# A change to a kernel

A Trainium2 kernel in raw Bass. Each change is traced through the code before it is run; then its result is given, and at the end why.

## The inputs

From the reference program:

~~~python
D_MODEL = 1024
BATCH = 1
SEQ = 1024
DEPTH = 1
D_MIX = D_MODEL
GLA_HEADS = 4
GLA_DV = (D_MIX // 2) // GLA_HEADS
GLA_DK = GLA_DV // 2
GLA_RANK = 16
GLA_GATE_NORMALIZER = 16.0
GLA_CHUNK = 64
ATT_Q_HEADS = 8
ATT_KV_HEADS = 2
ATT_HEAD_DIM = (D_MIX // 2) // ATT_Q_HEADS
ATT_WINDOW = 128
ATT_BLOCK = 128
ROT_DIM = ATT_HEAD_DIM // 4
ROPE_THETA = 500000.0
N_EXPERTS = 32
TOP_K = 4
D_FF = D_MODEL
SWIGLU_LIMIT = 7.0
SWIGLU_ALPHA = 1.702
MOE_BLOCK = 128
NORM_EPS = 1e-6
NEG_INF = -1e30
IN_SPLITS = (GLA_HEADS * GLA_DK, GLA_HEADS * GLA_DK, GLA_HEADS * GLA_DV, GLA_HEADS * GLA_DV, 2 * GLA_RANK, ATT_Q_HEADS * ATT_HEAD_DIM, ATT_KV_HEADS * ATT_HEAD_DIM, ATT_KV_HEADS * ATT_HEAD_DIM)
D_IN = sum(IN_SPLITS)
D_MIX_OUT = GLA_HEADS * GLA_DV + ATT_Q_HEADS * ATT_HEAD_DIM
kernel_name = 'hybrid_gla_swa_moe_block'
_drawn_inputs = setup_inputs
def setup_inputs(seed: int = 0) -> dict:
    key = jax.random.key(seed)
    ks = jax.random.split(key, 24)
    f32 = jnp.float32
    L, D = DEPTH, D_MODEL
    gk_w = GLA_HEADS * GLA_DK
    def nrm(k, shape, scale):
        return jax.random.normal(k, shape, f32) * scale
    return {
        'x': nrm(ks[0], (BATCH, SEQ, D), 1.0),
        'c': nrm(ks[1], (BATCH, D), 1.0),
        'w_ada': nrm(ks[2], (L, D, 6 * D), D ** -0.5),
        'b_ada': nrm(ks[3], (L, 6 * D), 0.02),
        'g_pre_mix': 1.0 + nrm(ks[4], (L, D), 0.02),
        'g_post_mix': 1.0 + nrm(ks[5], (L, D), 0.02),
        'w_in': nrm(ks[6], (L, D, D_IN), D ** -0.5),
        'w_gk_fwd': nrm(ks[7], (L, GLA_RANK, gk_w), GLA_RANK ** -0.5),
        'b_gk_fwd': nrm(ks[8], (L, gk_w), 0.1),
        'w_gk_bwd': nrm(ks[9], (L, GLA_RANK, gk_w), GLA_RANK ** -0.5),
        'b_gk_bwd': nrm(ks[10], (L, gk_w), 0.1),
        'g_gla_out': 1.0 + nrm(ks[11], (L, GLA_DV), 0.02),
        'attn_sink': nrm(ks[12], (L, ATT_Q_HEADS), 1.0),
        'w_out': nrm(ks[13], (L, D_MIX_OUT, D), D_MIX_OUT ** -0.5),
        'g_pre_ffn': 1.0 + nrm(ks[14], (L, D), 0.02),
        'g_post_ffn': 1.0 + nrm(ks[15], (L, D), 0.02),
        'w_router': nrm(ks[16], (L, D, N_EXPERTS), D ** -0.5),
        'b_router': nrm(ks[17], (L, N_EXPERTS), 0.01),
        'w_gate_up': nrm(ks[18], (L, N_EXPERTS, D, 2 * D_FF), D ** -0.5),
        'b_gate_up': nrm(ks[19], (L, N_EXPERTS, 2 * D_FF), 0.01),
        'w_down': nrm(ks[20], (L, N_EXPERTS, D_FF, D), D_FF ** -0.5),
        'b_down': nrm(ks[21], (L, N_EXPERTS, D), 0.01),
    }
def setup_inputs(seed=0):
    import zlib
    import numpy as np
    out = dict(_drawn_inputs(seed))
    spreads = {}
    factors = {'attn_sink': 8.0, 'g_post_ffn': 5.922, 'b_gate_up': 8.0, 'b_down': 8.0}
    for name, (base, spread) in spreads.items():
        noise = np.random.default_rng([zlib.crc32(name.encode()), seed]).standard_normal(out[name].shape)
        drawn = base * np.exp(spread * noise) if base else spread * noise
        out[name] = __import__('jax').numpy.asarray(drawn.astype(out[name].dtype))
    for name, factor in factors.items():
        out[name] = (out[name] * factor).astype(out[name].dtype)
    return out
~~~

## The kernel

This version passes the check below. Parts that the changes do not touch are left out, as marked.

~~~python
from contextlib import ExitStack
import numpy as np
import concourse.bass as bass
from concourse import mybir
P = 128
D = 1024
SEQ = 1024
NT = SEQ // P
KD = D // P
HEADS, DK, DV, RANK = 4, 64, 128, 16
CHUNK = 64
NCH = SEQ // CHUNK
QH, KVH, HD = 8, 2, 64
ROT = HD // 4
HALF = ROT // 2
THETA = 500000.0
NE, TOPK, FF = 32, 4, 1024
BLK = P
MAXB = SEQ * TOPK // BLK + NE
NS, RING = 3 * KD, 4
EPS = 1e-6
LIMIT, ALPHA = 7.0, 1.702
NEG = -1e30
# ... lines 24 to 27 left out
ALU = mybir.AluOpType
ACT = mybir.ActivationFunctionType
AX = mybir.AxisListType
C_Q, C_K, C_V, C_G, C_LR, C_AQ, C_AK = 0, 256, 512, 1024, 1536, 1568, 2080
def rotary_table():
    inv = (np.float32(THETA) ** (np.float32(-2.0) * np.arange(HALF, dtype=np.float32) / np.float32(ROT))).astype(np.float32)
    ang = (np.arange(SEQ, dtype=np.float32)[:, None] * inv[None, :]).astype(np.float32)
    t = np.stack([np.cos(ang), np.sin(ang)]).astype(np.float32)
    return np.ascontiguousarray(t.reshape(2, NT, P, HALF).transpose(2, 0, 1, 3).reshape(P, 2 * NT * HALF))
def block_kernel(nc, x, c, w_ada, b_ada, g_pre_mix, g_post_mix, w_in, w_gk_fwd, b_gk_fwd, w_gk_bwd, b_gk_bwd,
# ... lines 38 to 40 left out
    with ctx:
        def sb(name, shape, dt=F32):
            return ctx.enter_context(nc.sbuf_tensor(name, shape, dt))
        def sem(name):
            return ctx.enter_context(nc.semaphore(name))
        ctx.enter_context(nc.allow_non_contiguous_dma(reason="small index and vector loads"))
        h2_dram = nc.dram_tensor("h2_rows", [SEQ, D], F32, kind="Internal").ap()
        tok_dram = nc.dram_tensor("slot_token", [(MAXB + 1) * BLK, 1], I32, kind="Internal").ap()
        x1_dram = nc.dram_tensor("x1_rows", [SEQ, D], F32, kind="Internal").ap()
        mod_dram = nc.dram_tensor("mod_rows", [1, 4 * D], F32, kind="Internal").ap()
        y_dram = nc.dram_tensor("expert_rows", [MAXB * BLK, D], F32, kind="Internal").ap()
        rot_dram = nc.inline_tensor(rotary_table(), name="rotary_table")
        rot_dram = rot_dram.ap() if hasattr(rot_dram, "ap") else rot_dram
        W = sb("W", [P, 24576])
        R = sb("R", [P, 12288])
        Q = sb("Q", [P, 12288], F32R)
        hT = W[:, 0:8192].rearrange("p (k s) -> p k s", k=KD)
        ada_ring = W[:, 8192:16384].rearrange("p (r n) -> p r n", r=4)
        AQ = W[:, 8192:12288].rearrange("p (t n) -> p t n", t=NT)
        AKV = W[:, 12288:14336].rearrange("p (t n) -> p t n", t=NT)
        LR = W[0:RANK, 14336:16384].rearrange("p (b s) -> p b s", b=2)
        win_ring = W[:, 16384:24576].rearrange("p (r k n) -> p r k n", r=2, k=KD)
        GI = W[:, 16384:24576].rearrange("p (a s) -> p a s", a=8)
        wout_sb = W[:, 16384:24576].rearrange("p (k n) -> p k n", k=KD)
        O = W[:, 0:4096].rearrange("p (t n) -> p t n", t=NT)
        QKT = R[:, 0:4096].rearrange("p (a s) -> p a s", a=4)
        V = R[:, 4096:8192].rearrange("p (t n) -> p t n", t=NT)
        GG = R[:, 8192:12288].rearrange("p (t n) -> p t n", t=NT)
# ... lines 69 to 72 left out
        OT = R[:, 0:8192].rearrange("p (k s) -> p k s", k=KD)
        kT = R[:, 0:1024]
        qT = R[:, 1024:2048].rearrange("p (b n) -> p b n", b=2)
        SC = W[:, 4096:7168].rearrange("p (b j n) -> p b j n", b=2, j=4)
        xn2 = R[:, 8192:10240].rearrange("p (b d) -> p b d", b=2)
        h2T = R[:, 10240:11264].rearrange("p (k s) -> p k s", k=KD)
        WH = Q[:, 0:4096].rearrange("p (k n) -> p k n", k=KD)
        WL = Q[:, 4096:8192].rearrange("p (k n) -> p k n", k=KD)
        HH = Q[:, 8192:10240].rearrange("p (b k s) -> p b k s", b=2, k=KD)
        HL = Q[:, 10240:12288].rearrange("p (b k s) -> p b k s", b=2, k=KD)
# ... lines 83 to 86 left out
        XG = R[:, 0:1024]
# ... lines 88 to 91 left out
        AB = R[:, 1024:2048].rearrange("p (h n) -> p h n", h=2)
        YS = R[:, 2048:3072]
        BI = R[:, 3072:5120].rearrange("p (h a n) -> p h a n", h=2, a=2)
        GU = R[:, 5120:6144].rearrange("p (a n) -> p a n", a=2)
        GS, US = GU[:, 0, :], GU[:, 1, :]
        SG = R[:, 6144:6656]
        DG = R[:, 7168:9216].rearrange("p (j n) -> p j n", n=P)
        YR = W[:, 0:16384].rearrange("p (r n) -> p r n", r=16)
        FO = R[:, 0:4096].rearrange("p (r n) -> p r n", r=4)
        MODR = R[:, 8192:12288].rearrange("p (j n) -> p j n", j=4)
        GP1, S2, SH2 = (W[:, 5120 + j * D:5120 + (j + 1) * D] for j in range(3))
        GP2 = R[:, 11264:12288]
        XI = [W[:, 20480 + t * D:20480 + (t + 1) * D] for t in range(4)] + [R[:, 2048 + t * D:2048 + (t + 1) * D] for t in range(2)]
        X1 = W[:, 8192:16384].rearrange("p (t d) -> p t d", t=NT)
        XR = W[:, 16384:24576].rearrange("p (t d) -> p t d", t=NT)
# ... lines 107 to 117 left out
        bgT = sb("bgT", [P, 4])
        wgk = sb("wgk", [RANK, 2, 256])
        wlr = sb("wlr", [P, KD, 2 * RANK])
        wrt = sb("wrt", [P, KD, NE])
# ... lines 122 to 129 left out
        KS = W[:, 5120:5376].rearrange("p (b n) -> p b n", b=2)
        ST = W[:, 5376:5888].rearrange("p (b h n) -> p b h n", b=2, h=2)
        S = W[:, 5888:6144].rearrange("p (h n) -> p h n", h=2)
        am = sb("am", [P, 2, 6, 4])
        LG = W[:, 3584:3840].rearrange("p (t e) -> p t e", t=NT)
        M8 = sb("M8", [P, NT, 8])
        I8 = sb("I8", [P, NT, 8], U32)
        IF = sb("IF", [P, NT, TOPK])
        GT8 = sb("GT8", [P, NT, TOPK])
        gsum = sb("gsum", [P, 2, NT])
        OH = W[:, 2048:3072].rearrange("p (t k e) -> p t k e", t=NT, k=TOPK)
        OM = R[:, 11264:12288].rearrange("p (t k e) -> p t k e", t=NT, k=TOPK)
        MK = W[:, 3072:3328].rearrange("p (t e) -> p t e", t=NT)
        GM = W[:, 3840:4096].rearrange("p (t e) -> p t e", t=NT)
        GMT = R[0:NE, 10240:11264].rearrange("p (t e) -> p t e", t=NT)
        PO = W[:, 3328:3584].rearrange("p (t e) -> p t e", t=NT)
        cn = sb("cn", [P, 4, NE])
        iot = sb("iot", [P, 64])
        SL = sb("SL", [P, NT, TOPK])
        SLI = sb("SLI", [P, NT * TOPK], I32)
        TI = sb("TI", [P, NT], I32)
        EB = sb("EB", [1, MAXB])
        EBI = sb("EBI", [1, MAXB], I32)
        CEI = sb("CEI", [1, 2 * NE], I32)
        ZI = sb("ZI", [P, MAXB + 1], I32)
        IX = sb("IX", [P, 1], I32)
        bdn = R[0:NE, 9216:10240]
        PTv = [W[:, 7168:7552], W[:, 7552:7936]]
        SQ = sb("SQ", [P, D], mybir.dt.bfloat16)
        XS = W[:, 4096:5120]
        osq = R[:, 2048:2560].rearrange("p (h n) -> p h n", h=HEADS)
        OMX = W[0:1, 0:MAXB * NE]
        PS = ctx.enter_context(nc.psum_tensor("PS", [P, 8, 512], F32))
# ... lines 163 to 199 left out
        gg_done = sem("gg_done")
        z_ps = sem("z_ps")
        z_rd = sem("z_rd")
        z_exp = sem("z_exp")
        z_ln = sem("z_ln")
# ... lines 205 to 284 left out
        N_SMALL = 12
        HEAD_ORDER = (0, 2, 1, 3)
        N_FILL = 16 * (MAXB - NE) // NT
        GJ = 12 + NT
# ... lines 289 to 291 left out
        def _(sp):
            small = 0
            def load(dst, src):
                nonlocal small
                sp.dma_start(dst, src).then_inc(small_in, 16)
                small += 1
            load(cvec[:, :], c.rearrange("a (k p) -> (a k) p", p=P))
            load(bgk[0:2, :], b_gk_fwd.rearrange("a (k p) -> (a k) p", p=P))
            load(bgk[2:4, :], b_gk_bwd.rearrange("a (k p) -> (a k) p", p=P))
            load(wgk[:, 0, :], w_gk_fwd[0])
            load(wgk[:, 1, :], w_gk_bwd[0])
            load(wrt[:, :, :], w_router[0].rearrange("(k p) e -> p k e", p=P))
            load(rot[:, :, :, :].rearrange("p a t f -> p (a t f)"), rot_dram)
# ... lines 305 to 313 left out
            def ada(j):
                n, k = divmod(j, KD)
                if j >= 4:
                    sp.wait_ge(ada_used, j - 3)
                sp.dma_start(ada_ring[:, j % 4, :], w_ada[0, k * P:(k + 1) * P, n * 2048:(n + 1) * 2048]).then_inc(ada_in[j % 4], 16)
            def project(g):
                _, c0, n, slot = groups[g]
                if g >= 2:
                    sp.wait_ge(pj_ps, (8, 20, 28)[g - 2])
                sp.dma_start(win_ring[:, slot, :, 0:n], w_in[0, :, c0:c0 + n].rearrange("(k p) n -> p k n", p=P)).then_inc(win_in[slot], 16)
# ... lines 324 to 360 left out
                def gate_up(g):
                    h, k0 = g // 2, 4 * (g % 2)
                    for a_ in range(2):
                        c0 = a_ * FF + h * 512
                        sp.dma_start(raw[:, 4 * g:4 * g + 4, a_ * 512:(a_ + 1) * 512],
                                     w_gate_up[0, bass.ds(e, 1), k0 * P:(k0 + 4) * P, c0:c0 + 512].rearrange("a (k p) n -> p (a k) n", p=P)).then_inc(w_piece[g], 16)
                def biases():
                    for h in range(2):
                        sp.dma_start(BI[:, h, :, :], b_gate_up[0, bass.ds(e, 1), :].rearrange("o (a h n) -> o h a n", a=2, h=2)[:, h, :, :]
                                     .broadcast_to([P, 2, 512])).then_inc(bi_in, 16)
                def down(g):
                    sp.dma_start(raw[:, 16 + 4 * g:20 + 4 * g, :],
                                 w_down[0, bass.ds(e, 1), g * 512:(g + 1) * 512, :].rearrange("a (k p) n -> p (a k) n", p=P)).then_inc(w_piece[4 + g], 16)
# ... lines 374 to 412 left out
        def _(pl):
            n = 0
            def link(ins):
                nonlocal n
                n += 1
                ins.then_inc(pool, 1)
                pl.wait_ge(pool, n)
            def hold():
                pl.tensor_tensor(held[:, 0:1], mhalf[:, 0:1], mhalf[:, 1:2], ALU.mult).then_inc(held_done, 1)
            def rstd(dst, dim, ready):
                link(pl.tensor_scalar(dst, dst, 1.0 / dim, EPS, ALU.mult, ALU.add))
                pl.tensor_tensor(dst, dst, mhalf[:, 0:dst.shape[1]], ALU.pow).then_inc(ready, 1)
# ... lines 425 to 446 left out
            link(pl.affine_select(out=amask[:, 2, :], in_=amask[:, 2, :], compare_op=ALU.is_ge, fill=NEG, base=0,
                                  pattern=[[-1, P]], channel_multiplier=1))
            link(pl.iota(iot[:, :], pattern=[[1, 64]], base=0, channel_multiplier=0, allow_small_or_imprecise_dtypes=True))
            link(pl.iota(TI[:, :], pattern=[[P, NT]], base=0, channel_multiplier=1))
            pl.nop().then_inc(const_done, 1)
# ... lines 452 to 485 left out
            def final_rstd(t):
                pl.wait_ge(f_ssq, t + 1)
                rstd(st[:, 40 + t:41 + t], D, f_rstd)
# ... lines 489 to 502 left out
        def _(pe):
            def tr(dst, src, n=P):
                return pe.transpose(dst, src, ident[0:n, 0:n])
            pe.wait_ge(const_done, 1)
            pe.wait_ge(small_in, 16 * N_SMALL)
            tr(PS[:, 0, 0:KD], cvec[:, :], KD)
            tr(PS[:, 0, 16:20], bgk[:, :], 4).then_inc(vec_T, 1)
            def modulation(n):
                if n % 4 == 0:
                    pe.wait_ge(ada_used, 8 * (n // 4) + 8)
                if n >= 2:
                    pe.wait_ge(mod_ready, n - 1)
                pe.matmul(PS[:, 6 + n % 2, :], ones[:, :], acc[n // 4][:, (n % 4) * 512:(n % 4 + 1) * 512], start=True, stop=True).then_inc(mod_ps, 1)
            for n in range(4):
                modulation(n)
            for t in range(NT):
                pe.wait_ge(h_row, t + 1)
                if t >= 2:
                    pe.wait_ge(h_ready, 2 * (t - 1))
                for k in range(KD):
                    m = tr(PS[:, 2 * (t % 2) + k // 4, (k % 4) * P:(k % 4 + 1) * P], xn[:, t % 2, k * P:(k + 1) * P])
                    if k % 4 == 3:
                        m.then_inc(h_tps, 1)
            j = 0
            def freed(q):
                if GJ <= q < GJ + NT:
                    pe.wait_ge(gg_done, q - GJ + 1)
                else:
                    pe.wait_ge(pj_ev, q + 1 - (NT if q >= GJ else 0))
            def bank():
                nonlocal j
                if j >= 6:
                    freed(j - 6)
                j += 1
                return (j - 1) % 6
            pe.wait_ge(h_ready, 2 * NT)
            for g, (what, c0, n, slot) in enumerate(groups):
                if g == 1:
                    for n_ in range(4, 12):
                        modulation(n_)
                    pe.wait_ge(mod_ready, 12)
                if what == "qk":
                    pe.wait_ge(win_in[slot], 16)
                    for a in range(4):
                        for s in range(2):
                            b = bank()
                            for k in range(KD):
                                m = pe.matmul(PS[:, b, :], win_ring[:, slot, k, a * P:(a + 1) * P], hT[:, k, s * 512:(s + 1) * 512],
                                              start=(k == 0), stop=(k == KD - 1))
                            m.then_inc(pj_ps, 1)
                    for d in range(2):
                        for s in range(2):
                            b = bank()
                            for k in range(KD):
                                m = pe.matmul(PS[0:RANK, b, :], wlr[:, k, d * RANK:(d + 1) * RANK], hT[:, k, s * 512:(s + 1) * 512],
                                              start=(k == 0), stop=(k == KD - 1))
                            m.then_inc(pj_ps, 1)
                else:
                    for t in range(NT):
                        q = NT * (g - 1) + t
                        b = bank()
                        pe.wait_ge(hl_done, q + 1)
                        for k in range(KD):
                            if t == 0:
                                pe.wait_ge(wl_done, NT * (g - 1) + k + 1)
                            for step, (rows, piece) in enumerate(((HH, WH), (HH, WL), (HL, WH))):
                                m = pe.matmul(PS[:, b, 0:n], rows[:, q % 2, k, :], piece[:, k, 0:n],
                                              start=(k == 0 and step == 0), stop=(k == KD - 1 and step == 2))
                        m.then_inc(pj_ps, 1)
            freed(j - 1)
            def gate_logits(u, s):
                p, d = divmod(u, 2)
                if u or s:
                    pe.wait_ge(z_rd, 2 * u + s)
                pe.matmul(PS[:, 7, :], wgk[:, d, p * P:(p + 1) * P], LR[:, d, s * 512:(s + 1) * 512],
                          start=True, stop=True).then_inc(z_ps, 1)
            gate_logits(0, 0)
            gate_logits(0, 1)
            for u in range(4):
                p, d = divmod(u, 2)
                pe.wait_ge(gi_ready, u + 1)
                def first(i):
                    t = i if d == 0 else NT - 1 - i
                    n = 8 * u + i
                    ts = slice(t * P, (t + 1) * P)
                    if n:
                        pe.wait_ge(gl_ksr, n)
                        pe.wait_ge(gl_str, n)
                    tr(PS[:, 0, 0:P], GI[:, 3, ts]).then_inc(gl_ks, 1)
                    for h in range(2):
                        hs = slice(64 * h, 64 * h + 64)
                        m = pe.matmul(PS[:, 1 + h, 0:P], GI[hs, 1, ts], GI[hs, 0, ts], start=True, stop=True)
                    m.then_inc(gl_st, 1)
                first(0)
                for i in range(NT):
                    t = i if d == 0 else NT - 1 - i
                    n = 8 * u + i
                    order = (0, 1) if d == 0 else (1, 0)
                    if n:
                        pe.wait_ge(gl_ev, n)
                        pe.wait_ge(gl_s, 2 * n + u + (1 if i else 0))
                    pe.wait_ge(gl_ksr, n + 1)
                    for q, ch in enumerate(order):
                        cs = slice(64 * ch, 64 * ch + 64)
                        for h in range(2):
                            m = pe.matmul(PS[64 * h:64 * h + 64, 5 + ch, 0:P], KS[cs, n % 2, 64 * h:64 * h + 64],
                                          V[cs, t, (2 * p + h) * DV:(2 * p + h + 1) * DV], start=True, stop=True)
                        m.then_inc(gl_u, 1)
                    pe.wait_ge(gl_str, n + 1)
                    for h in range(2):
                        m = pe.matmul(PS[:, 3 + h, 0:P], ST[:, n % 2, h, :], V[:, t, (2 * p + h) * DV:(2 * p + h + 1) * DV],
                                      start=True, stop=False, skip_group_check=True)
                    m.then_inc(gl_in, 1)
                    if i + 1 < NT:
                        first(i + 1)
                    for q, ch in enumerate(order):
                        cs = slice(64 * ch, 64 * ch + 64)
                        pe.wait_ge(gl_s, 2 * n + u + 1 + q)
                        for h in range(2):
                            hs = slice(64 * h, 64 * h + 64)
                            m = pe.matmul(PS[cs, 3 + h, 0:P], GI[hs, 2, t * P + 64 * ch:t * P + 64 * ch + 64],
                                          S[hs, q, :], start=False, stop=True, skip_group_check=True)
                        m.then_inc(gl_o if q else gl_i, 1)
                    if u < 3 and i < 2:
                        gate_logits(u + 1, i)
            pe.wait_ge(gl_ev, 32)
            pe.wait_ge(rot_ready, 1)
# ... lines 630 to 634 left out
            def queries(t):
                if t:
                    pe.wait_ge(at_pr, 8 * t - 5)
                for cc in range(4):
                    m = tr(PS[:, 4, cc * P:(cc + 1) * P], AQ[:, t, cc * P:(cc + 1) * P])
                m.then_inc(at_T, 1)
            def scores(w):
                t, s = divmod(w, 2)
                lo, hi = max(0, t - 1), min(NT, t + 2)
                pe.wait_ge(at_Tr, 3 + t)
                for j in range(4):
                    cc, g = 2 * s + j // 2, j % 2
                    gs = slice(64 * g, 64 * g + 64)
                    if w:
                        pe.wait_ge(at_sr, 4 * w + j - 3)
                    pe.matmul(PS[:, j, 0:(hi - lo) * P], qT[gs, t % 2, cc * P:(cc + 1) * P], kT[gs, lo * P:hi * P],
                              start=True, stop=True).then_inc(at_s, 1)
            def products(w):
                t, s = divmod(w, 2)
                lo, hi = max(0, t - 1), min(NT, t + 2)
                def with_v(n):
                    q, g = 4 * w + n, n // 2
                    pe.wait_ge(at_pr, q + 1)
                    if w and n % 2 == 0:
                        pe.wait_ge(at_or, 2 * w + g - 1)
                    for b in range(hi - lo):
                        m = pe.matmul(PS[64 * (n % 2):64 * (n % 2) + 64, 6 + g, 0:P], AKV[:, lo + b, P + g * HD:P + (g + 1) * HD],
                                      PTv[q % 2][:, b * P:(b + 1) * P], start=(b == 0), stop=(b == hi - lo - 1))
                    if n % 2:
                        m.then_inc(at_o, 1)
# ... lines 665 to 694 left out
            def h2_transposed(t):
                pe.wait_ge(h2_row, t + 1)
                if t:
                    pe.wait_ge(h2_tr, 2 * t)
                for k in range(KD):
                    m = tr(PS[:, 4 + k // 4, (k % 4) * P:(k % 4 + 1) * P], xn2[:, t % 2, k * P:(k + 1) * P])
                    if k % 4 == 3:
                        m.then_inc(h2_tps, 1)
            def logits(t):
                pe.wait_ge(h2_tr, 2 * t + 2)
                if t:
                    pe.wait_ge(lg_ready, t)
                for k in range(KD):
                    m = pe.matmul(PS[:, 6, 0:NE], h2T[:, k, :], wrt[:, k, :], start=(k == 0), stop=(k == KD - 1))
                m.then_inc(lg_ps, 1)
# ... lines 710 to 722 left out
            pe.wait_ge(mk_ready, 1)
            pe.matmul(PS[:, 0, 0:256], ones[:, :], MK[:, :, :].rearrange("p t e -> p (t e)"), start=True, stop=True)
            pe.matmul(PS[:, 1, 0:256], tri[:, :], MK[:, :, :].rearrange("p t e -> p (t e)"), start=True, stop=True).then_inc(po_ps, 1)
            pe.wait_ge(gates_ready, 1)
            for t in range(NT):
# ... lines 728 to 731 left out
            def x_T():
                for k in range(KD):
                    m = tr(PS[:, 6 + k // 4, (k % 4) * P:(k % 4 + 1) * P], XG[:, k * P:(k + 1) * P])
                m.then_inc(tx_ps, 1)
            def product(s, i):
                h, k = divmod(s, KD)
                rows_h, rows_l = (XTh, XTl) if h < 2 else (ATh, ATl)
                pe.wait_ge(lo_done, i * NS + (NS + s + 1))
                for step, (rows, piece) in enumerate(((rows_h, hi), (rows_h, lo), (rows_l, hi))):
                    for a in range(2):
                        m = pe.matmul(PS[:, 2 * h + a, :], rows[:, k, :], piece[:, s % RING, a * 512:(a + 1) * 512],
                                      start=(k == 0 and step == 0), stop=(k == KD - 1 and step == 2))
                m.then_inc(ring_used, 1)
            def act_T(h, bk):
                for k in range(4):
                    m = tr(PS[:, bk, k * P:(k + 1) * P], AB[:, h, k * P:(k + 1) * P])
                m.then_inc(ta_ps, 1)
# ... lines 749 to 774 left out
            for t in range(NT):
# ... lines 776 to 781 left out
                for s in range(2):
                    pe.matmul(PS[:, 2 * (t % 4) + s, :], GMT[:, t, :], bdn[:, s * 512:(s + 1) * 512], start=True, stop=False)
                for k in (2, 3):
                    j = TOPK * t + k
# ... lines 786 to 791 left out
        def _(a):
            n = 0
            def link(ins):
                nonlocal n
                n += 1
                ins.then_inc(act, 1)
                a.wait_ge(act, n)
# ... lines 799 to 809 left out
            def weights_high(g, k):
                _, c0, nn, slot = groups[g]
                if k == 0:
                    a.wait_ge(win_in[slot], 16 * (g // 2 + 1))
                    if g > 1:
                        a.wait_ge(pj_ps, 12 + NT * (g - 1))
                a.activation(WH[:, k, 0:nn], win_ring[:, slot, k, 0:nn], ACT.Copy).then_inc(wh_done, 1)
            def rows_high(q):
                if q >= 2:
                    a.wait_ge(pj_ps, 12 + q - 1)
                a.activation(HH[:, q % 2, :, :], hT[:, :, (q % NT) * P:(q % NT + 1) * P], ACT.Copy).then_inc(hh_done, 1)
            j = 0
            for g, (what, c0, nn, slot) in enumerate(groups):
                if what == "qk":
# ... lines 824 to 835 left out
                    for d in range(2):
                        for s in range(2):
                            a.wait_ge(pj_ps, j + 1)
                            a.activation(LR[:, d, s * 512:(s + 1) * 512], PS[0:RANK, j % 6, :], ACT.Copy).then_inc(pj_ev, 1)
                            j += 1
                    continue
                for t in range(NT):
                    a.wait_ge(pj_ps, j + 1)
                    if what == "v":
                        a.activation(V[:, t, :], PS[:, j % 6, :], ACT.Copy).then_inc(pj_ev, 1)
                    elif what == "g":
                        if t == 0:
                            a.wait_ge(mod_st, 16)
                        a.activation(GG[:, t, :], PS[:, j % 6, :], ACT.Sigmoid).then_inc(gg_sig, 1)
                    elif what == "aq":
                        a.activation(AQ[:, t, :].rearrange("p (c g d) -> p g c d", c=4, g=2),
                                     PS[:, j % 6, :].rearrange("p (g c d) -> p g c d", g=2, c=4), ACT.Copy).then_inc(pj_ev, 1)
# ... lines 853 to 855 left out
                    last_group = g == len(groups) - 1
                    if t == NT - 1 and not last_group:
                        weights_high(g + 1, 0)
                    if not (last_group and t >= NT - 2):
                        rows_high(NT * (g - 1) + t + 2)
                    if t == NT - 1 and not last_group:
                        for k in range(1, KD):
                            weights_high(g + 1, k)
            a.wait_ge(fill_st, N_FILL)
            def log_sigmoid(u):
                a.wait_ge(z_exp, u + 1)
                link(a.activation(GI[:, 5, :], GI[:, 5, :], ACT.Exp, scale=-1.0))
                a.activation(GI[:, 5, :], GI[:, 5, :], ACT.Ln, bias=1.0).then_inc(z_ln, 1)
            log_sigmoid(0)
            for u in range(4):
# ... lines 871 to 880 left out
                for i in range(NT):
# ... lines 882 to 885 left out
                    a.activation(KS[:, m % 2, :], PS[:, 0, 0:P], ACT.Copy).then_inc(gl_ksr, 1)
                    if u < 3 and i == 3:
                        log_sigmoid(u + 1)
            for b in range(2):
                a.wait_ge(at_T, b + 1)
                a.activation(kT[:, b * 512:(b + 1) * 512], PS[:, b, :], ACT.Copy).then_inc(at_Tr, 1)
            def queries(t):
                a.wait_ge(at_T, 3 + t)
                a.activation(qT[:, t % 2, :], PS[:, 4, :], ACT.Copy).then_inc(at_Tr, 1)
            def width(w):
                t = w // 2
                return (min(NT, t + 2) - max(0, t - 1)) * P
            def exponential(w, j):
                a.wait_ge(at_m, w + 1)
                if j < 4:
                    sc = SC[:, w % 2, j, 0:width(w)]
                    a.activation(sc, sc, ACT.Exp, bias=am[:, w % 2, 1, j:j + 1], accum_out=am[:, w % 2, 2, j:j + 1]).then_inc(at_e, 1)
                else:
                    a.activation(am[:, w % 2, 4, :], am[:, w % 2, 3, :], ACT.Exp).then_inc(at_e, 1)
            def outputs(w, g):
                a.wait_ge(at_o, 2 * w + g + 1)
                t, s = divmod(w, 2)
                a.activation(OT[:, 4 + 2 * g + s, t * P:(t + 1) * P], PS[:, 6 + g, 0:P], ACT.Copy).then_inc(at_or, 1)
            queries(0)
            for j in range(5):
                exponential(0, j)
            for w in range(2 * NT):
                if w % 2 and w + 1 < 2 * NT:
                    queries((w + 1) // 2)
                for r in range(4):
# ... lines 916 to 930 left out
            def h2_out(t):
                for s in range(2):
                    a.wait_ge(h2_tps, 2 * t + s + 1)
                    if t:
                        a.wait_ge(lg_ps, t)
                    a.activation(h2T[:, 4 * s:4 * s + 4, :], PS[:, 4 + s, :].rearrange("p (k s) -> p k s", k=4), ACT.Copy).then_inc(h2_tr, 1)
# ... lines 937 to 959 left out
            def high(s, i, e1, ahead=False):
                if s % 4 == 0:
                    a.wait_ge(w_piece[s // 4], e1 * (32 if s < 16 else 16))
                if s == 8:
                    a.wait_ge(bi_in, e1 * 32)
                if i is not None:
                    a.wait_ge(ring_used, i * NS + (s + 1 + (NS if ahead else 0)))
                elif s >= RING:
                    a.wait_ge(ring_used, s + 1)
                a.activation(hi[:, s % RING, :], raw[:, s, :], ACT.Copy).then_inc(hi_done, 1)
            def x_high(count):
                a.wait_ge(tx_ps, count)
                a.activation(Q[:, 8192:9216].rearrange("p (a n) -> p a n", a=2), PS[:, 6:8, :], ACT.Copy).then_inc(xh_done, 1)
# ... lines 973 to 978 left out
            def from_sigmoid(i, e1, e_next):
                def sigmoid(h):
                    a.wait_ge(gu_g, i * 2 + (h + 1))
                    a.activation(SG, GS, ACT.Sigmoid, scale=ALPHA).then_inc(gu_sig, 1)
                def act_high(h, bk):
                    a.wait_ge(ta_ps, i * 2 + (h + 1))
                    a.activation(ATh[:, 4 * h:4 * h + 4, :], PS[:, bk, :].rearrange("p (k s) -> p k s", k=4), ACT.Copy).then_inc(ah_done, 1)
# ... lines 986 to 999 left out
                if e_next is not None:
                    for s in range(3):
                        high(s, i, e_next, ahead=True)
                a.wait_ge(ring_used, i * NS + (NS + RING))
                a.wait_ge(yb_st, i * 16 + 16)
                a.activation(YS.rearrange("p (a n) -> p a n", a=2), PS[:, 4:6, :], ACT.Copy).then_inc(yb_rd, 1)
                if e_next is not None:
                    high(3, i, e_next, ahead=True)
                a.wait_ge(yb_rd, i + 2)
                a.dma_start(y_dram[bass.ds(i * BLK, BLK), :], YS).then_inc(yb_st, 16)
                if e_next is not None:
                    for s in range(RING, 12):
                        high(s, i, e_next, ahead=True)
            with a.Fori(0, last) as i:
                e1 = a.value_load(EBI[0:1, bass.ds(i, 1)], min_val=1, max_val=NE)
# ... lines 1015 to 1022 left out
        def _(v):
            n = 0
            def link(ins):
                nonlocal n
                n += 1
                ins.then_inc(dve, 1)
                v.wait_ge(dve, n)
# ... lines 1030 to 1036 left out
            def ada(j):
                nn, k = divmod(j, KD)
                v.wait_ge(ada_in[j % 4], 16 * (j // 4 + 1))
                if k:
                    v.wait_ge(ada_used, j)
                ac = acc[nn]
                v.scalar_tensor_tensor(out=ac, in0=ada_ring[:, j % 4, :], scalar=cT[:, 0, k:k + 1], in1=ac,
                                       op0=ALU.mult, op1=ALU.add).then_inc(ada_used, 1)
            def modulation(m):
                v.wait_ge(mod_ps, m + 1)
                what, s = divmod(m, 2)
                hs = slice(s * 512, (s + 1) * 512)
                src = PS[:, 6 + m % 2, :]
                if what in (0, 3):
                    ins = v.tensor_copy((SH1 if what == 0 else MODR[:, 2, :])[:, hs], src)
                elif what in (1, 4):
                    dst = (S1 if what == 1 else MODR[:, 1, :])[:, hs]
                    ins = v.scalar_tensor_tensor(out=dst, in0=src, scalar=1.0, in1=dst, op0=ALU.add, op1=ALU.mult)
                else:
                    dst = (MODR[:, 0, :] if what == 2 else MODR[:, 3, :])[:, hs]
                    ins = v.tensor_tensor(dst, src, dst, ALU.mult)
                ins.then_inc(mod_ready, 1)
# ... lines 1059 to 1071 left out
            def weights_low(g, k):
                _, c0, nn, slot = groups[g]
                v.wait_ge(wh_done, NT * (g - 1) + k + 1)
                v.tensor_tensor(WL[:, k, 0:nn], win_ring[:, slot, k, 0:nn], WH[:, k, 0:nn].bitcast(F32), ALU.subtract).then_inc(wl_done, 1)
            def rows_low(q):
                v.wait_ge(hh_done, q + 1)
                v.tensor_tensor(HL[:, q % 2, :, :], hT[:, :, (q % NT) * P:(q % NT + 1) * P], HH[:, q % 2, :, :].bitcast(F32),
                                ALU.subtract).then_inc(hl_done, 1)
            def group_low(g):
                weights_low(g, 0)
                rows_low(NT * (g - 1) + 1)
                for k in range(1, KD):
                    weights_low(g, k)
            rows_low(0)
            group_low(1)
            v.wait_ge(g_in, 48)
            for m in range(4, 12):
                modulation(m)
            for q in range(2, NT + 1):
                rows_low(q)
            group_low(2)
            for t in range(NT):
                j = GJ + t
                v.wait_ge(gg_sig, t + 1)
                link(v.tensor_tensor(GG[:, t, :], PS[:, j % 6, :], GG[:, t, :], ALU.mult))
                v.nop().then_inc(gg_done, 1)
                v.tensor_tensor(GG[:, t, :].rearrange("p (h n) -> p h n", h=HEADS), GG[:, t, :].rearrange("p (h n) -> p h n", h=HEADS),
                                ggla[:, :].unsqueeze(1).broadcast_to([P, HEADS, DV]), ALU.mult).then_inc(dve, 1)
                n += 1
                if t < NT - 1:
                    rows_low(NT + t + 2)
            group_low(3)
            for q in range(2 * NT + 2, 3 * NT + 1):
                rows_low(q)
            group_low(4)
            for q in range(3 * NT + 2, 4 * NT):
                rows_low(q)
            chv = lambda ap: ap.rearrange("p (c s) -> p c s", s=CHUNK)
            def prepare(u, step):
                d = u % 2
                if step in (0, 1):
                    v.wait_ge(z_ps, 2 * u + step + 1)
                    v.tensor_scalar(GI[:, 4, step * 512:(step + 1) * 512], PS[:, 7, :], bgT[:, 2 * d + u // 2:2 * d + u // 2 + 1], None,
                                    ALU.add).then_inc(z_rd, 1)
                elif step == 2:
                    v.wait_ge(z_rd, 2 * u + 2)
                    v.scalar_tensor_tensor(out=GI[:, 5, :], in0=GI[:, 4, :], scalar=-1.0, in1=GI[:, 4, :], op0=ALU.mult, op1=ALU.max).then_inc(z_exp, 1)
                elif step == 3:
                    v.wait_ge(z_ln, u + 1)
                    link(v.scalar_tensor_tensor(out=GI[:, 7, :], in0=GI[:, 4, :], scalar=0.0, in1=GI[:, 5, :], op0=ALU.min, op1=ALU.subtract))
                elif step == 4:
                    if u == 0:
                        v.wait_ge(scan_ready, 1)
                    link(v.tensor_tensor_scan(GI[:, 4 if d == 0 else 6, :], scanm, GI[:, 7, :], 0.0, ALU.mult, ALU.add))
                elif step == 5 and d:
                    link(v.tensor_tensor(GI[:, 5, :], GI[:, 7, :], GI[:, 6, :], ALU.subtract))
                    link(v.tensor_tensor(chv(GI[:, 4, :]), chv(GI[:, 5, :]), chv(GI[:, 6, :])[:, :, CHUNK - 1:CHUNK].broadcast_to([P, NCH, CHUNK]), ALU.add))
                elif step == 6:
                    ref, last = (CHUNK // 2 - 1, CHUNK - 1) if d == 0 else (CHUNK // 2, 0)
                    b = chv(GI[:, 4, :])
                    v.tensor_tensor(chv(GI[:, 6, :]), b, b[:, :, ref:ref + 1].broadcast_to([P, NCH, CHUNK]), ALU.subtract).then_inc(ex_in, 1)
                    v.tensor_tensor(chv(GI[:, 7, :]), b[:, :, last:last + 1].broadcast_to([P, NCH, CHUNK]), b, ALU.subtract).then_inc(ex_in, 1)
            def rotary(h):
                cos, sin = rot[:, 0, :, :], rot[:, 1, :, :]
                hv = (AQ if h < QH else AKV[:, :, 0:P]).rearrange("p t (h d) -> p t h d", d=HD)
                x1, x2 = hv[:, :, h % QH, 0:HALF], hv[:, :, h % QH, HALF:ROT]
                v.tensor_tensor(rtmp[:, 0, :, :], x1, cos, ALU.mult)
                v.tensor_tensor(rtmp[:, 1, :, :], x2, sin, ALU.mult)
                v.tensor_tensor(rtmp[:, 2, :, :], x2, cos, ALU.mult)
                link(v.tensor_tensor(rtmp[:, 3, :, :], x1, sin, ALU.mult))
                v.tensor_tensor(x1, rtmp[:, 0, :, :], rtmp[:, 1, :, :], ALU.subtract)
                link(v.tensor_tensor(x2, rtmp[:, 2, :, :], rtmp[:, 3, :, :], ALU.add))
            for step in range(7):
                prepare(0, step)
            v.wait_ge(fill_st, N_FILL)
            for u in range(4):
                p, d = divmod(u, 2)
                q, k = QKT[:, p, :], QKT[:, 2 + p, :]
                if u:
                    v.wait_ge(gl_o, 8 * u)
                    v.wait_ge(gl_s, 17 * u)
                v.memset(S[:, 0, :], 0.0).then_inc(gl_s, 1)
                for part, (a_, src) in enumerate(((0, q), (1, k), (3, k), (2, q))):
                    v.wait_ge(ex_out, 5 * u + part + 1 + (part == 3))
                    ins = v.tensor_tensor(GI[:, a_, :], GI[:, a_, :], src, ALU.mult)
                link(ins)
                v.nop().then_inc(gi_ready, 1)
                def masked(i):
                    m = 8 * u + i
                    v.wait_ge(gl_st, m + 1)
                    if m >= 2:
                        v.wait_ge(gl_in, m - 1)
                    v.tensor_tensor(ST[:, m % 2, :, :], PS[:, 1:3, 0:P],
                                    cmask[:, d, :].unsqueeze(1).broadcast_to([P, 2, P]), ALU.mult).then_inc(gl_str, 1)
                masked(0)
                for i in range(NT):
                    t = i if d == 0 else NT - 1 - i
                    m = 8 * u + i
                    for qq, ch in enumerate((0, 1) if d == 0 else (1, 0)):
                        v.wait_ge(gl_u, 2 * m + qq + 1)
                        v.wait_ge(gl_s, 2 * m + u + 1 + qq)
                        if qq == 1:
                            if i + 1 < NT:
                                masked(i + 1)
                            v.wait_ge(gl_i, m + 1)
                        elif m:
                            v.wait_ge(gl_o, m)
                        v.scalar_tensor_tensor(out=S[:, 1 - qq, :], in0=S[:, qq, :], scalar=dec[:, 2 * t + ch:2 * t + ch + 1],
# ... lines 1180 to 1185 left out
                    else:
                        v.tensor_tensor(o, src, o, ALU.add).then_inc(gl_ev, 1)
                    if u < 3 and i < 7:
                        prepare(u + 1, i)
                    elif u == 3:
                        rotary(i)
                        if i >= NT - 2:
# ... lines 1193 to 1195 left out
            def gla_squares(t):
                o = O[:, t, :].rearrange("p (h n) -> p h n", h=HEADS)
                link(v.tensor_tensor(osq, o, o, ALU.mult))
                v.tensor_reduce(st[:, 48:52], osq, AX.X, ALU.add).then_inc(og_ssq, 1)
            def gla_gate(t):
                o = O[:, t, :].rearrange("p (h n) -> p h n", h=HEADS)
                v.wait_ge(og_rstd, t + 1)
                link(v.tensor_tensor(o, o, st[:, 48:52].unsqueeze(2).broadcast_to([P, HEADS, DV]), ALU.mult))
                v.tensor_tensor(O[:, t, :], O[:, t, :], GG[:, t, :], ALU.mult).then_inc(og_ready, 1)
            def masked_max(w):
                t, s = divmod(w, 2)
                lo, hi = max(0, t - 1), min(NT, t + 2)
                nn = (hi - lo) * P
                am0 = lo - (t - 1)
                A = am[:, w % 2, :, :]
# ... lines 1211 to 1225 left out
            def normalised(w):
                nn = (min(NT, w // 2 + 2) - max(0, w // 2 - 1)) * P
                A = am[:, w % 2, :, :]
                v.wait_ge(at_e, 5 * w + 5)
                link(v.tensor_tensor(A[:, 5, :], A[:, 2, :], A[:, 4, :], ALU.add))
                link(v.reciprocal(A[:, 5, :], A[:, 5, :]))
                for j in HEAD_ORDER:
                    sc = SC[:, w % 2, j, 0:nn]
                    v.tensor_scalar(sc, sc, A[:, 5, j:j + 1], None, ALU.mult).then_inc(at_n, 1)
# ... lines 1235 to 1240 left out
            def top4(t):
                v.wait_ge(lg_ps, t + 1)
                link(v.tensor_tensor(LG[:, t, :], PS[:, 6, 0:NE], brt[:, :], ALU.add))
                v.nop().then_inc(lg_ready, 1)
                link(v.max(M8[:, t, :], LG[:, t, :]))
                link(v.max_index(I8[:, t, :], M8[:, t, :], LG[:, t, :]))
                link(v.tensor_copy(IF[:, t, :], I8[:, t, 0:TOPK]))
                link(v.tensor_tensor(OH[:, t, :, :], iot[:, 0:NE].unsqueeze(1).broadcast_to([P, TOPK, NE]),
                                     IF[:, t, :].unsqueeze(2).broadcast_to([P, TOPK, NE]), ALU.is_equal))
                link(v.tensor_reduce(MK[:, t, :], OH[:, t, :, :].rearrange("p k e -> p e k"), AX.X, ALU.add))
# ... lines 1251 to 1317 left out
            def low(s, i, ahead=False):
                v.wait_ge(hi_done, s + 1 if i is None else i * NS + (s + 1 + (NS if ahead else 0)))
                v.tensor_tensor(lo[:, s % RING, :], raw[:, s, :], hi_f[:, s % RING, :], ALU.subtract).then_inc(lo_done, 1)
            def x_low(count):
                v.wait_ge(xh_done, count)
                v.tensor_tensor(Q[:, 9216:10240].rearrange("p (a n) -> p a n", a=2), PS[:, 6:8, :],
                                Q[:, 8192:9216].bitcast(F32).rearrange("p (a n) -> p a n", a=2), ALU.subtract).then_inc(xl_done, 1)
# ... lines 1325 to 1327 left out
            def block(i, more):
                def act_low(h, bk):
                    v.wait_ge(ah_done, i * 2 + (h + 1))
                    v.tensor_tensor(ATl[:, 4 * h:4 * h + 4, :], PS[:, bk, :].rearrange("p (k s) -> p k s", k=4),
                                    ATh[:, 4 * h:4 * h + 4, :].bitcast(F32), ALU.subtract).then_inc(al_done, 1)
# ... lines 1333 to 1362 left out
                if more:
                    for s in range(RING):
                        low(s, i, ahead=True)
            with v.Fori(0, last) as i:
                block(i, True)
            block(last, False)
            def finished(t):
                f = FO[:, t % 4, :]
                v.wait_ge(f_rstd, t + 1)
                v.wait_ge(x_again[t // 4], 32)
                link(v.scalar_tensor_tensor(out=f, in0=f, scalar=st[:, 40 + t:41 + t], in1=GP2, op0=ALU.mult, op1=ALU.mult))
                v.tensor_tensor(f, f, XR[:, t, :], ALU.add).then_inc(f_out, 1)
# ... lines 1375 to 1391 left out
_INS = ['x', 'c', 'w_ada', 'b_ada', 'g_pre_mix', 'g_post_mix', 'w_in', 'w_gk_fwd', 'b_gk_fwd', 'w_gk_bwd', 'b_gk_bwd',
        'g_gla_out', 'attn_sink', 'w_out', 'g_pre_ffn', 'g_post_ffn', 'w_router', 'b_router',
        'w_gate_up', 'b_gate_up', 'w_down', 'b_down']
_OUTS = [((1, SEQ, D), 'float32')]
def kernel(**inputs):
# ... lines 1397 to 1402 left out
    for name in _INS:
        a = _np.ascontiguousarray(inputs[name])
        arrays[f"in_{name}_dram"] = a
        args.append(nc.dram_tensor(f"in_{name}_dram", a.shape, _mybir.dt.from_np(a.dtype), kind="ExternalInput").ap())
    for i, (shape, dtype) in enumerate(_OUTS):
        dt = _mybir.dt.from_np(_np.dtype(dtype))
        args.append(nc.dram_tensor(f"out_{i}_dram", shape, dt, kind="ExternalOutput").ap())
# ... lines 1410 to 1413 left out
~~~

## The check

Each version is built for the chip and then run in the instruction-level simulator with its race detector on. The run must end, and the outputs must be finite and agree with the reference within bounds. A version can fail by a data race, a semaphore race, a deadlock, NaN or inf, wrong values, a read of memory that it has not written, or a refusal by the build. The simulator fills memory that was never written with NaN and refuses most reads of bytes that still belong to an earlier tile. The race detector takes semaphore waits and drains, with what follows from them, as order. Queue order serves between TensorE's matmuls and transposes, except in the row-tile case below; on another engine it does not order a compute instruction's write after an earlier compute instruction's read, whatever the distance. It also counts as data races, when nothing orders them, two engines on one PSUM bank and 32-partition quadrant, reads included; two matmuls from different row tiles of one tiling mode into one bank and quadrant; and two Pool instructions in which different Q7 cores both read or both write the same 16 partitions, the cores being counted from each operand's start partition. A wait on an engine's compute instruction covers its earlier compute instructions. Most reads of SBUF or PSUM bytes last written under another tensor's name are refused, padding included.

## Change 1, to the kernel above

~~~diff
--- before.py
+++ after.py
@@ -535,12 +535,21 @@
                     freed(j - 6)
                 j += 1
                 return (j - 1) % 6
+            def gate_logits(u, s):
+                p, d = divmod(u, 2)
+                if u or s:
+                    pe.wait_ge(z_rd, 2 * u + s)
+                pe.matmul(PS[:, 7, :], wgk[:, d, p * P:(p + 1) * P], LR[:, d, s * 512:(s + 1) * 512],
+                          start=True, stop=True).then_inc(z_ps, 1)
             pe.wait_ge(h_ready, 2 * NT)
             for g, (what, c0, n, slot) in enumerate(groups):
                 if g == 1:
                     for n_ in range(4, 12):
                         modulation(n_)
                     pe.wait_ge(mod_ready, 12)
+                if g == 4:
+                    gate_logits(0, 0)
+                    gate_logits(0, 1)
                 if what == "qk":
                     pe.wait_ge(win_in[slot], 16)
                     for a in range(4):
@@ -570,14 +579,6 @@
                                               start=(k == 0 and step == 0), stop=(k == KD - 1 and step == 2))
                         m.then_inc(pj_ps, 1)
             freed(j - 1)
-            def gate_logits(u, s):
-                p, d = divmod(u, 2)
-                if u or s:
-                    pe.wait_ge(z_rd, 2 * u + s)
-                pe.matmul(PS[:, 7, :], wgk[:, d, p * P:(p + 1) * P], LR[:, d, s * 512:(s + 1) * 512],
-                          start=True, stop=True).then_inc(z_ps, 1)
-            gate_logits(0, 0)
-            gate_logits(0, 1)
             for u in range(4):
                 p, d = divmod(u, 2)
                 pe.wait_ge(gi_ready, u + 1)
@@ -1100,12 +1101,6 @@
                 n += 1
                 if t < NT - 1:
                     rows_low(NT + t + 2)
-            group_low(3)
-            for q in range(2 * NT + 2, 3 * NT + 1):
-                rows_low(q)
-            group_low(4)
-            for q in range(3 * NT + 2, 4 * NT):
-                rows_low(q)
             chv = lambda ap: ap.rearrange("p (c s) -> p c s", s=CHUNK)
             def prepare(u, step):
                 d = u % 2
@@ -1141,7 +1136,15 @@
                 link(v.tensor_tensor(rtmp[:, 3, :, :], x1, sin, ALU.mult))
                 v.tensor_tensor(x1, rtmp[:, 0, :, :], rtmp[:, 1, :, :], ALU.subtract)
                 link(v.tensor_tensor(x2, rtmp[:, 2, :, :], rtmp[:, 3, :, :], ALU.add))
-            for step in range(7):
+            group_low(3)
+            for q in range(2 * NT + 2, 3 * NT + 1):
+                rows_low(q)
+            group_low(4)
+            for q in range(3 * NT + 2, 4 * NT):
+                rows_low(q)
+                if q < 3 * NT + 5:
+                    prepare(0, q - 3 * NT - 2)
+            for step in range(3, 7):
                 prepare(0, step)
             v.wait_ge(fill_st, N_FILL)
             for u in range(4):
~~~

### Trace

1. The diff, in order.
 - PE: `gate_logits` is defined earlier, unchanged (PSUM bank 7, `wgk`, `LR`, waits on `z_rd`, increments `z_ps`).
 - PE: at `g == 4`, `gate_logits(0, 0)` and `gate_logits(0, 1)` are issued before that group's tiles.
 - PE: the same definition and calls are removed after `freed(j - 1)`.
 - DVE: `group_low(3)`, `group_low(4)` and their `rows_low` loops move below the definitions of `prepare` and `rotary`.
 - DVE: `prepare(0, 0..2)` now follows `rows_low(26)`, `rows_low(27)`, `rows_low(28)`. Steps 3 to 6 stay after the loop. Touched: `GI[:, 4]`, `GI[:, 5]`, bank 7, `z_rd`, `z_exp`.

2. Is `LR` written before the early read? `LR` is evacuated by ACT as tiles j = 8..11, each with `pj_ev`. At `g == 4` PE has run `bank()` for j up to 35, so its last `freed(29)` waited `pj_ev >= 29 + 1 - 8 = 22`. The twelve group-0 evacuations lie below 22, so `LR` is complete. `wgk` is under the opening `small_in` wait.

3. Is bank 7 free? Projections use `(j - 1) % 6`, banks 0 to 5. `modulation(11)` used bank 6 + 1 = 7, and PE waited `mod_ready, 12` at `g == 1`, so DVE had read it. Nothing printed between then and `g == 4` uses bank 7.

4. Do the early writes into `GI` hit live weights? `GI[:, 4]` is W 20480:21504 and `GI[:, 5]` is W 21504:22528, inside ring slot 1 (20480:24576). The `project` waits (8, 20, 28) show alternating slots, so group 3 is slot 1's last user and group 4 sits in slot 0. ACT's reads of group 3 finish with `wh_done` 24, DVE's with `wl_done` 24. PE waited `wl_done` up to 8 * 2 + 8 = 24 during group 3, and only then issues the matmul that raises `z_ps`. DVE waits `z_ps >= 1` before writing, so its own earlier reads are ordered through PE as well.

5. Can the new waits all be met? PE at `g == 4` issues `gate_logits(0, 0)`: u = s = 0, no wait, `z_ps` becomes 1. `gate_logits(0, 1)` meets `if u or s: pe.wait_ge(z_rd, 2 * u + s)`, which is `z_rd >= 1`. PE's queue stops there, before the first tile of group 4. By then `pj_ps` can reach 12 + 8 * 3 = 36.

6. Who raises `z_rd` to 1? The printed producer is `prepare` step 0, `.then_inc(z_rd, 1)`. DVE reaches it only after `rows_low(26)`, since the loop starts at 3 * 8 + 2 = 26 and calls `rows_low(q)` before `prepare(0, q - 26)`.

7. Can DVE get there? `group_low(4)` waits `wh_done` 25..32 and `rows_low(25)` waits `hh_done >= 26`.
 - ACT `weights_high(4, k)` comes at group 3, t = 7; its guard is `pj_ps >= 12 + 24 = 36`, met.
 - `rows_high(25)` is issued there too, guard `pj_ps >= 12 + 25 - 1 = 36`, met.
 So `group_low(4)` completes. Then `rows_low(26)` executes `v.wait_ge(hh_done, 27)`.

8. Who supplies `hh_done` 27? It is `rows_high(26)`, from `NT * (g - 1) + t + 2` = 24 + 0 + 2, hence ACT's group 4, t = 0. ACT first waits `pj_ps, j + 1` with j = 36, so 37, and `rows_high(26)` has guard `pj_ps >= 12 + 26 - 1 = 37` as well. The 37th increment is PE's group 4, t = 0 tile, queued behind the stalled `gate_logits(0, 1)`.

9. Could the counts be off by one, so that ACT is already ahead? The last loop call is t = 5 of group 4, 24 + 5 + 2 = 31, and the first is 8 * 0 + 0 + 2 = 2, so rows 0 and 1 come from the unprinted prologue: 32 rows in all, matching DVE's q = 0..31. The index holds. `HH` has two buffers, so row 26 really must await tile 24. The cycle is PE (`z_rd` 1) on DVE (`hh_done` 27) on ACT (`pj_ps` 37) on PE.

10. Remaining places. Steps 1 and 2 of `prepare` would also pair with waits PE can meet only after that first stall. Steps 3 to 6 are never reached.

11. Weighing: memory, bank and operand checks on the moved accesses close by waits. The three-engine cycle depends on no timing and arises on every schedule, as group 4 begins. The forecast is a deadlock.

Verdict before the run: it deadlocks (chance of passing: 2 in 100).

### Result

The version deadlocked.

~~~text
DeadlockException: Deadlock detected!
simulate(): machine quiescent with 33 timeline(s) still parked — deadlock:
  core 0 I-136: parked on SemWait { wait: SyncWait { sync_type: semaphore, id: 159, ant_name: Some("gl_o"), wait_mode: sem_ge_imm, wait_value: Some(32), wait_reg: None }, receive_overhead_ns: 0 }
  core 0 I-1676: parked on SemWait { wait: SyncWait { sync_type: semaphore, id: 147, ant_name: Some("z_rd"), wait_mode: sem_ge_imm, wait_value: Some(1), wait_reg: None }, receive_overhead_ns: 29 }
  core 0 I-414: parked on SemWait { wait: SyncWait { sync_type: semaphore, id: 139, ant_name: Some("pj_ev"), wait_mode: sem_ge_imm, wait_value: Some(36), wait_reg: None }, receive_overhead_ns: 35 }
  core 0 I-4236: parked on SemWait { wait: SyncWait { sync_type: semaphore, id: 138, ant_name: Some("pj_ps"), wait_mode: sem_ge_imm, wait_value: Some(37), wait_reg: None }, receive_overhead_ns: 8 }
[cut]
~~~

## Trying a fix

Steps 5 to 9 found this fault. The message's `z_rd` 1 is PE in `gate_logits(0, 1)`, and `pj_ps` 37 is ACT before group 4's first evacuation; DVE's `hh_done` 27 lies, likely, in the cut part. A repair must read bank 7 before `rows_low(26)`.

~~~diff
--- before.py
+++ after.py
@@ -1142,7 +1142,7 @@
             group_low(4)
             for q in range(3 * NT + 2, 4 * NT):
-                rows_low(q)
                 if q < 3 * NT + 5:
                     prepare(0, q - 3 * NT - 2)
+                rows_low(q)
             for step in range(3, 7):
                 prepare(0, step)
~~~

`prepare(0, 0)` needs only `z_ps` 1, and `group_low(4)` before it needs nothing from group 4's tiles, so `z_rd` reaches 1 and tile 24 can follow. `prepare(0, 1)` finds `z_ps` 2. The `GI` writes come after `wh_done` 32 and, through PE's `wl_done` 24, after DVE's reads of slot 1. The later `S` memset stays ordered through `z_ln` and `pj_ps` 44. The remaining risk lies in left-out lines, and it looks small. Chance of passing: 90 in 100.

The patched version passed the check.

The pass confirms that reading bank 7 before `rows_low(26)` breaks the cycle; the patched version was not run on a chip. It is a cure and keeps both early logits and the interleaving. "A repair must read bank 7 before `rows_low(26)`" is too strong: by the counts, `gate_logits(0, 1)` placed after tile 24 on PE would serve too (not run). Slot 1 is inferred from the `project` waits, since `groups` is left out; DVE's `hh_done` wait follows from the counts, but its line is not among the printed messages.

## Why change 1 failed

The rule comes from the code: each engine runs its queue in order, so a wait moved forward holds back everything queued behind it, including work that its own producer may need. In the kernel before the change, both logits followed the last tile and `prepare(0, …)` followed every `rows_low`.

A chip would hang too (not run): the Trainium skill's page on debugging hangs lists unsatisfiable semaphore waits as a cause.

The trace in hindsight. The forecast was right, and for the real cause. Steps 5 to 8 decided it.

Step 10 is false in part: "Steps 1 and 2 of `prepare` would also pair with waits PE can meet". Step 2 waits `v.wait_ge(z_rd, 2 * u + 2)`, which DVE's own `prepare` steps 0 and 1 raise; of these two, only step 1 waits on PE's `z_ps`.

Step 4's slots rest on the left-out `groups`, inferred from the `project` waits. The patched version keeps both early logits and the early writes of `GI[:, 4]` and `GI[:, 5]`, so its pass clears those accesses in the check, as steps 2 to 4 argued.

To carry over. When an instruction with a wait is moved forward on one engine's queue, follow who raises that count through every engine's order, and check that none of them needs work now queued behind the wait.
